# A change to a kernel

A Trainium2 kernel in Tile for eight cores. Each change is traced through the code before it is run; then its result is given, and at the end why.

## The inputs

From the reference program:

~~~python
D_MODEL = 1024
BATCH = 1
SEQ = 1024
DEPTH = 1
DEC_BATCH = 1
DEC_SEQ = 512
PAST_LEN = 128
A_HEADS = 8
A_HEAD_DIM = 128
A_WIDTH = A_HEADS * A_HEAD_DIM
B_WIDTH = D_MODEL
CONV_WIDTH = 3
CHUNK = 64
EPS = 1e-6
F_MIN = 1e-20
SPLIT_WIDTHS = (A_WIDTH, A_WIDTH, A_WIDTH, A_WIDTH, A_WIDTH, B_WIDTH, B_WIDTH, B_WIDTH, B_WIDTH, D_MODEL, D_MODEL)
PROJ_WIDTH = sum(SPLIT_WIDTHS)
SPLIT_POINTS = tuple(sum(SPLIT_WIDTHS[:j + 1]) for j in range(len(SPLIT_WIDTHS) - 1))
kernel_name = "hgrn2_shortconv_gated_hybrid_encoder"
_drawn_inputs = setup_float32
def setup_float32(seed: int = 0) -> dict:
    key = jax.random.key(0)
    ks = jax.random.split(key, 14)
    f32 = jnp.float32
    nrm = jax.random.normal
    return {
        "x_prompt": nrm(ks[0], (BATCH, SEQ, D_MODEL), f32),
        "x_sample": nrm(ks[1], (DEC_BATCH, DEC_SEQ, D_MODEL), f32),
        "norm_g": 1.0 + 0.05 * nrm(ks[2], (DEPTH, D_MODEL), f32),
        "w_in": nrm(ks[3], (DEPTH, D_MODEL, PROJ_WIDTH), f32) * (D_MODEL ** -0.5),
        "lb_fwd": 1.0 + 0.1 * nrm(ks[4], (DEPTH, A_WIDTH), f32),
        "lb_bwd": 1.0 + 0.1 * nrm(ks[5], (DEPTH, A_WIDTH), f32),
        "hnorm_g": 1.0 + 0.05 * nrm(ks[6], (DEPTH, A_WIDTH), f32),
        "conv_w": nrm(ks[7], (DEPTH, CONV_WIDTH, B_WIDTH), f32) * (CONV_WIDTH ** -0.5),
        "conv_b": 0.02 * nrm(ks[8], (DEPTH, B_WIDTH), f32),
        "w_a": nrm(ks[9], (DEPTH, A_WIDTH, D_MODEL), f32) * (A_WIDTH ** -0.5),
        "w_b": nrm(ks[10], (DEPTH, B_WIDTH, D_MODEL), f32) * (B_WIDTH ** -0.5),
        "w_o": nrm(ks[11], (DEPTH, D_MODEL, D_MODEL), f32) * (D_MODEL ** -0.5),
        "final_g": 1.0 + 0.05 * nrm(ks[12], (D_MODEL,), f32),
    }
def setup_float32(seed=0):
    import zlib
    import numpy as np
    out = dict(_drawn_inputs(seed))
    spreads = {}
    factors = {'hnorm_g': 3.718, 'conv_b': 8.0}
    for name, (base, spread) in spreads.items():
        noise = np.random.default_rng([zlib.crc32(name.encode()), seed]).standard_normal(out[name].shape)
        drawn = base * np.exp(spread * noise) if base else spread * noise
        out[name] = __import__('jax').numpy.asarray(drawn.astype(out[name].dtype))
    for name, factor in factors.items():
        out[name] = (out[name] * factor).astype(out[name].dtype)
    return out
def setup_inputs():
    return {k: jnp.asarray(v).astype(jnp.bfloat16) for k, v in setup_float32(0).items()}
~~~

## The kernel

This version passes the check below.

~~~python
from contextlib import ExitStack
import ml_dtypes
import numpy as np
import concourse.bass as bass
from concourse import mybir
BF = mybir.dt.bfloat16
F32 = mybir.dt.float32
U8 = mybir.dt.uint8
ACT = mybir.ActivationFunctionType
ALU = mybir.AluOpType
ENG = mybir.EngineType
D = 1024
KT = 8
EPS = 1e-6
F_MIN = 1e-20
LEVELS = (1, 2, 4, 8, 16, 32, 64)
ALL = [list(range(8))]
S_Q, S_FF, S_FB, S_I, S_ZA, S_CB, S_CC, S_CX, S_ZB = range(9)
def input_shard_spec():
    return {}
def _ap(t, off, dims):
    a = t[:]
    return bass.AP(a.tensor, a.offset + off, [list(a.ap[0])] + [list(d) for d in dims])
def kernel(tc, ins, outs):
    nc = tc.nc
    pid = nc.sync.partition_id()
    gpid = nc.gpsimd.partition_id()
    masks_np = np.zeros((128, 5, 128), np.uint8)
    s_i = np.arange(128)[:, None]
    t_i = np.arange(128)[None, :]
    for li, b in enumerate(LEVELS[:5]):
        masks_np[:, li, :] = ((s_i // b) ^ 1) == (t_i // b)
    masks_d = nc.inline_tensor(masks_np, name="lvl_masks")
    ident_d = nc.inline_tensor(np.eye(128, dtype=ml_dtypes.bfloat16), name="ident_c")
    pair_d = nc.inline_tensor(((s_i % 64) == (t_i % 64)).astype(np.float32), name="pair_c")
    groups = [(0, 0), (0, 512), (1, 0)]
    xin = (ins["x_prompt"], ins["x_sample"])
    with ExitStack() as es:
        cp = es.enter_context(tc.sbuf_pool(name="const", bufs=1))
        wp = es.enter_context(tc.sbuf_pool(name="work", bufs=2))
        pp = es.enter_context(tc.psum_pool(name="ps", bufs=2))
        es.enter_context(tc.manual_schedule(engines={ENG.PE, ENG.Activation, ENG.DVE, ENG.Pool, ENG.SP}))
        def scr(name):
            return wp.tile([128, 512], BF, name=name, tag="scr", bufs=7)
        def sc_tile(shape):
            return pp.tile(shape, F32, name="sc", bufs=2)
        def after(engine, tile_ap, dep_ap):
            engine.tensor_copy(tile_ap, dep_ap)
        xo_p = cp.tile([128, D], BF, name="xo_p")
        xo_s = cp.tile([64, D], BF, name="xo_s")
        for b in range(2):
            nc.sync.dma_start(out=xo_p[b * 64:(b + 1) * 64], in_=xin[0][0, bass.ds(pid * 64 + b * 512, 64), :])
        nc.sync.dma_start(out=xo_s[:], in_=xin[1][0, bass.ds(pid * 64, 64), :])
        gb = cp.tile([128, D], BF, name="gb")
        nc.scalar.dma_start(out=gb[:], in_=ins["norm_g"][0].unsqueeze(0).to_broadcast([128, D]))
        ident = cp.tile([128, 128], BF, name="ident")
        nc.scalar.dma_start(out=ident[:], in_=ident_d[:, :])
        wv = ins["w_in"][0].rearrange("(k p) (s c) -> p k s c", p=128, s=11)
        w9 = [cp.tile([128, KT, 128], BF, name=f"w9_{s}", tag=f"w9_{s}") for s in range(9)]
        def load_w9(s):
            nc.sync.dma_start(out=w9[s][:], in_=wv[:, :, s, bass.ds(pid * 128, 128)])
        ones = cp.tile([128, 128], BF, name="ones")
        neghalf = cp.tile([128, 4], F32, name="neghalf")
        warm = cp.tile([128, 4], BF, name="warm")
        nc.vector.memset(neghalf[:], -0.5)
        nc.vector.memset(ones[:], 1.0)
        nc.scalar.activation(warm[:], neghalf[:], ACT.Sigmoid)
        w_g = [cp.tile([128, KT, D], BF, name=f"w_g{h}", tag=f"big{h}") for h in range(2)]
        wgv = ins["w_in"][0].rearrange("(k p) c -> p k c", p=128)
        NE = 4
        for h in range(2):
            nc.sync.dma_start(out=w_g[0][:, h * 4:h * 4 + 4, :NE * 128], in_=wgv[:, h * 4:h * 4 + 4, 9 * D:9 * D + NE * 128])
        load_w9(S_Q)
        hme = cp.tile([128, KT, 192], BF, name="hme")
        hT = [cp.tile([128, KT, 512], BF, name=f"hT{g}", tag=f"hT{g}") for g in range(3)]
        own = ((xo_p, 128, 0), (xo_s, 64, 128))
        xn = [wp.tile([128, D], BF, name="xn_p", tag="y1p", bufs=1), wp.tile([128, D], BF, name="xn_s", tag="y1s", bufs=1)]
        for j, (xo, n, off) in enumerate(own):
            ss = wp.tile([128, 1], F32, name="ss", bufs=2)
            junk = wp.tile([128, D], BF, name="junk", bufs=1)
            nc.scalar.activation(junk[:n], xo[:n], ACT.Square, accum_out=ss[:n])
            nc.vector.tensor_tensor(xn[j][:n], xo[:n], gb[:n], ALU.mult)
            ms = wp.tile([128, 1], F32, name="ms", bufs=2)
            nc.vector.tensor_scalar(ms[:n], ss[:n], 1.0 / D, EPS, ALU.mult, ALU.add)
            rs = wp.tile([128, 1], F32, name="rs", bufs=2)
            nc.gpsimd.tensor_tensor(rs[:n], ms[:n], neghalf[:n, 0:1], ALU.pow)
            nc.vector.tensor_scalar(xn[j][:n], xn[j][:n], rs[:n], None, ALU.mult)
            tp = pp.tile([128, KT, n], BF, name="tp", bufs=1) if j == 0 else pp.tile([128, KT, n], BF, name="sc", bufs=2)
            for k in range(KT):
                nc.tensor.transpose(tp[:, k, :], xn[j][:n, k * 128:(k + 1) * 128], ident[:n, :n])
            nc.vector.tensor_copy(hme[:, 0:4, off:off + n], tp[:, 0:4, :])
            nc.scalar.activation(hme[:, 4:8, off:off + n], tp[:, 4:8, :], ACT.Copy)
        after(nc.vector, w9[S_FF][:, 0, 0:1], hme[:, 0, 0:1])
        for s in (S_FF, S_FB, S_I):
            load_w9(s)
        masks = cp.tile([128, 5, 128], U8, name="masks")
        nc.sync.dma_start(out=masks[:], in_=masks_d[:, :, :])
        gates = [cp.tile([128, 16, 128], BF, name="gt_p"), cp.tile([128, 16, 64], BF, name="gt_s")]
        NT = (128, 64)
        OFF = (0, 128)
        def pj(shape):
            return pp.tile(shape, F32, name="pj", bufs=3)
        def u_gate(j, m0, nm):
            ps = pj([128, nm, NT[j]])
            for h in range(nm):
                m = m0 + h
                for k in range(KT):
                    nc.tensor.matmul(ps[:, h, :], w_g[m // 8][:, k, (m % 8) * 128:(m % 8 + 1) * 128],
                                     hme[:, k, OFF[j]:OFF[j] + NT[j]], start=(k == 0), stop=(k == KT - 1))
            nc.scalar.activation(gates[j][:, m0:m0 + nm, :], ps[:], ACT.Sigmoid)
        with tc.collective(replica_groups=ALL, shared_outs=[h[:] for h in hT], sems=3) as cc:
            def bc(g):
                return cc.remote_dma_broadcast_einops(hT[g][:], hme[:, :, g * 64:(g + 1) * 64], remote_sem=cc.sems[g],
                                                      repeat="R p k t -> S p k (R t)")
            i0 = bc(0)
            u_gate(0, 0, 4)
            u_gate(1, 0, 4)
            hold = cp.tile([128, 4], BF, name="hold")
            nc.gpsimd.tensor_copy(hold[:, 0:1], gates[1][:, 0, 0:1])
            i1 = bc(1)
            i2 = bc(2)
            cc.wait_inc(cc.sems[0], i0, acquire=[hT[0][:]])
            cc.wait_inc(cc.sems[1], i1, acquire=[hT[1][:]])
            cc.wait_inc(cc.sems[2], i2, acquire=[hT[2][:]])
        after(nc.vector, w9[S_CX][:, 0, 0:1], hT[0][:, 0, 0:1])
        for s in (S_CX, S_CC, S_CB):
            load_w9(s)
        for h in range(2):
            nc.sync.dma_start(out=w_g[0][:, h * 4:h * 4 + 4, NE * 128:], in_=wgv[:, h * 4:h * 4 + 4, 9 * D + NE * 128:10 * D])
        hg = cp.tile([128, 1], F32, name="hg")
        cw = cp.tile([128, 3], F32, name="cw")
        cb = cp.tile([128, 1], F32, name="cb")
        nc.gpsimd.dma_start(out=cw[:], in_=ins["conv_w"][0].rearrange("t c -> c t")[bass.ds(gpid * 128, 128), :])
        nc.gpsimd.dma_start(out=cb[:], in_=ins["conv_b"][0, bass.ds(gpid * 128, 128)].rearrange("(p o) -> p o", o=1))
        nc.gpsimd.dma_start(out=hg[:], in_=ins["hnorm_g"][0, bass.ds(gpid * 128, 128)].rearrange("(p o) -> p o", o=1))
        for k in range(0, KT, 2):
            nc.sync.dma_start(out=w_g[1][:, k:k + 2], in_=wgv[:, k:k + 2, 10 * D:])
        for s in (S_ZB, S_ZA):
            load_w9(s)
        w_t = {}
        for n in ("w_b", "w_a"):
            w_t[n] = cp.tile([128, KT, D], BF, name=n)
            wd = ins[n][0].rearrange("(k p) c -> p k c", p=128)
            for k in range(0, KT, 2):
                nc.sync.dma_start(out=w_t[n][:, k:k + 2], in_=wd[:, k:k + 2])
        pair = cp.tile([128, 128], F32, name="pair")
        nc.sync.dma_start(out=pair[:], in_=pair_d[:, :])
        xs2 = cp.tile([128, 512], BF, name="xs2")
        for h in range(2):
            nc.sync.dma_start(out=xs2[h * 64:(h + 1) * 64], in_=xin[1][0, bass.ds(pid * 64, 64), h * 512:(h + 1) * 512])
        def proj(g, s):
            ps = pj([128, 512])
            for k in range(KT):
                nc.tensor.matmul(ps[:], w9[s][:, k, :], hT[g][:, k, :], start=(k == 0), stop=(k == KT - 1))
            return ps
        q_sb, Q, K, DL, v_sb, A, Ktok = {}, {}, {}, {}, {}, {}, {}
        def u_q(g):
            q_sb[g] = cp.tile([128, 512], BF, name=f"q{g}")
            nc.scalar.activation(q_sb[g][:], proj(g, S_Q)[:], ACT.Copy, scale=128.0 ** -0.5)
            Q[g] = cp.tile([128, 2, 512], BF, name=f"Q{g}")
            K[g] = cp.tile([128, 2, 512], BF, name=f"K{g}")
            DL[g] = {1: wp.tile([128, 2, 512], F32, name="D_1", bufs=2)}
        def u_f(g, s, di, ki):
            ps = proj(g, s)
            d = DL[g][1][:, di, :]
            nc.scalar.activation(d, ps[:], ACT.Sigmoid)
            nc.scalar.activation(K[g][:, ki, :], ps[:], ACT.Sigmoid, scale=-1.0)
            nc.vector.tensor_scalar(d, d, F_MIN, None, ALU.max)
            nc.vector.tensor_tensor(Q[g][:, di, :], q_sb[g][:], d, ALU.mult)
        def u_v(g):
            ps = pj([128, 4, 128])
            for i in range(4):
                for k in range(KT):
                    nc.tensor.matmul(ps[:, i, :], hT[g][:, k, i * 128:(i + 1) * 128], w9[S_I][:, k, :],
                                     start=(k == 0), stop=(k == KT - 1))
            v_sb[g] = cp.tile([128, 4, 128], BF, name=f"v{g}")
            nc.scalar.activation(v_sb[g][:], ps[:], ACT.Copy)
        cu = [cp.tile([128, 1026], BF, name="cu_p"), cp.tile([128, 514], BF, name="cu_s")]
        for seq, n in ((0, 1024), (1, 512)):
            nc.vector.memset(cu[seq][:, 0:1], 0.0)
            nc.vector.memset(cu[seq][:, n + 1:n + 2], 0.0)
        cx, cv = {}, {}
        ub = cp.tile([128, 8, 192], BF, name="ub")
        ua = [cp.tile([128, 8, 128], BF, name="ua_p"), cp.tile([128, 8, 64], BF, name="ua_s")]
        sza = {}
        def u_cx(g):
            cx[g] = scr("cx")
            nc.scalar.activation(cx[g][:], proj(g, S_CX)[:], ACT.Copy)
        def u_cc(g):
            seq, t0 = groups[g]
            nc.vector.tensor_tensor(cu[seq][:, 1 + t0:513 + t0], proj(g, S_CC)[:], cx[g][:], ALU.mult)
        def u_cb(g):
            seq, t0 = groups[g]
            u = cu[seq]
            t1 = wp.tile([128, 512], F32, name="cv1", bufs=1)
            nc.scalar.activation(t1[:], u[:, t0 + 1:t0 + 513], ACT.Identity, bias=cb[:], scale=cw[:, 1:2])
            nc.vector.scalar_tensor_tensor(t1[:], u[:, t0:t0 + 512], cw[:, 0:1], t1[:], ALU.mult, ALU.add)
            t3 = scr("cv3")
            nc.vector.scalar_tensor_tensor(t3[:], u[:, t0 + 2:t0 + 514], cw[:, 2:3], t1[:], ALU.mult, ALU.add)
            ps = proj(g, S_CB)
            cv[g] = scr("cv4")
            nc.vector.tensor_tensor(cv[g][:], ps[:], t3[:], ALU.mult)
        def u_zb(g):
            ps = proj(g, S_ZB)
            sg = scr("szb")
            nc.scalar.activation(sg[:], ps[:], ACT.Silu)
            r = lambda a: a.rearrange("p (a b) -> p a b", b=64)
            nc.vector.tensor_tensor(ub[:, :, g * 64:(g + 1) * 64], r(cv[g][:]), r(sg[:]), ALU.mult)
        def u_za(g):
            sza[g] = cp.tile([128, 512], BF, name=f"sza{g}")
            nc.scalar.activation(sza[g][:], proj(g, S_ZA)[:], ACT.Silu)
        def t_diag(g):
            kk = scr("kk")
            nc.vector.tensor_tensor(kk[:], K[g][:, 0, :], K[g][:, 1, :], ALU.add)
            sc = sc_tile([128, 4, 128])
            for c in range(4):
                sl = slice(c * 128, (c + 1) * 128)
                nc.tensor.matmul(sc[:, c, :], kk[:, sl], q_sb[g][:, sl], start=True, stop=True)
            A[g] = cp.tile([128, 4, 128], BF, name=f"A{g}")
            nc.scalar.activation(A[g][:], sc[:], ACT.Copy)
            d_next(g, 1)
        def d_next(g, b):
            nb = 512 // b
            nxt = wp.tile([128, 2, nb // 2], F32, name=f"D_{2 * b}", bufs=2 if b < 64 else 3)
            v = DL[g][b][:].rearrange("p d (j two) -> p d j two", two=2)
            nc.vector.tensor_tensor(nxt[:], v[:, :, :, 0], v[:, :, :, 1], ALU.mult)
            DL[g][2 * b] = nxt
        def t_level(g, li):
            b = LEVELS[li]
            nb = 512 // b
            sc = sc_tile([128, 4, 128])
            for c in range(4):
                for p in range(2):
                    o = c * 128 + (1 - p) * b
                    nc.tensor.matmul(_ap(sc, o, [[2 * b, 64 // b], [1, b]]), K[g][:, p, c * 128:(c + 1) * 128],
                                     _ap(Q[g], (1 - p) * 512 + o, [[2 * b, 64 // b], [1, b]]), start=True, stop=True)
            dd = [[512 + b, 2], [2 * b, nb // 2], [1, b]]
            qm = _ap(DL[g][b], 1, [[nb - 1, 2], [2, nb // 2], [0, b]])
            km = _ap(DL[g][b], nb + 1, [[-(nb + 1), 2], [2, nb // 2], [0, b]])
            nc.vector.tensor_tensor(_ap(Q[g], 0, dd), _ap(Q[g], 0, dd), qm, ALU.mult)
            nc.gpsimd.tensor_tensor(_ap(K[g], 0, dd), _ap(K[g], 0, dd), km, ALU.mult)
            if b < 64:
                d_next(g, 2 * b)
            if b <= 16:
                nc.vector.copy_predicated(A[g][:], masks[:, li, :].unsqueeze(1).to_broadcast([128, 4, 128]), sc[:])
            else:
                for i in range(128 // b):
                    rows = slice(i * b, (i + 1) * b)
                    cols = slice((i ^ 1) * b, ((i ^ 1) + 1) * b)
                    nc.scalar.activation(A[g][rows, :, cols], sc[rows, :, cols], ACT.Copy)
        def t_ktok(g):
            kt = pp.tile([128, 8, 128], BF, name="tp", bufs=1)
            for p in range(2):
                for c in range(4):
                    nc.tensor.transpose(kt[:, p * 4 + c, :], K[g][:, p, c * 128:(c + 1) * 128], ident[:])
            Ktok[g] = wp.tile([128, 8, 128], BF, name="Ktok", bufs=2)
            nc.scalar.activation(Ktok[g][:], kt[:], ACT.Copy)
        o_ps, S = {}, {}
        def t_av(g):
            o_ps[g] = pp.tile([128, 4, 128], F32, name="o", bufs=2)
            for c in range(4):
                nc.tensor.matmul(o_ps[g][:, c, :], v_sb[g][:, c, :], A[g][:, c, :], start=(c == 0), stop=False,
                                 skip_group_check=True)
        prevS = {}
        def t_state(g, p, first, last):
            t = sc_tile([128, 4, 128])
            order = list(range(4)) if p == 0 else list(range(3, -1, -1))
            if last:
                order_kv = order[:-1]
            else:
                order_kv = order
            for c in order_kv:
                nc.tensor.matmul(t[:, c, :], Ktok[g][:, p * 4 + c, :], v_sb[g][:, c, :], start=True, stop=True)
            if first:
                prevS[p] = None
            for c in order:
                S[g, c, p] = prevS[p]
                if c not in order_kv:
                    break
                new = wp.tile([128, 128], BF, name=f"S{p}", bufs=8)
                if prevS[p] is None:
                    nc.vector.tensor_copy(new[:], t[:, c, :])
                else:
                    nc.vector.scalar_tensor_tensor(new[:], prevS[p][:], DL[g][128][:, 1 - p, c:c + 1], t[:, c, :],
                                                   ALU.mult, ALU.add)
                prevS[p] = new
        def t_inter(g):
            todo = [(c, p) for c in range(4) for p in range(2) if S[g, c, p] is not None]
            for n, (c, p) in enumerate(todo):
                nc.tensor.matmul(o_ps[g][:, c, :], S[g, c, p][:], Q[g][:, 1 - p, c * 128:(c + 1) * 128], start=False,
                                 stop=(n == len(todo) - 1), skip_group_check=True)
        ot, dg = {}, {}
        def t_o1(g):
            o = o_ps[g]
            sq = scr("sq")
            nc.scalar.activation(sq[:], o[:].rearrange("p a b -> p (a b)"), ACT.Square)
            ot[g] = scr("ot")
            nc.vector.scalar_tensor_tensor(ot[g][:], o[:].rearrange("p a b -> p (a b)"), hg[:], sza[g][:], ALU.mult, ALU.mult)
            sp = sc_tile([128, 4])
            for c in range(4):
                nc.tensor.matmul(sp[:, c:c + 1], sq[:, c * 128:(c + 1) * 128], ones[:, 0:1], start=True, stop=True)
            ms = wp.tile([128, 4], F32, name="oms")
            nc.vector.tensor_scalar(ms[:], sp[:], 1.0 / 128, EPS, ALU.mult, ALU.add)
            rs = wp.tile([128, 4], F32, name="ors")
            nc.gpsimd.tensor_tensor(rs[:], ms[:], neghalf[:], ALU.pow)
            dg[g] = scr("dg")
            nc.vector.tensor_tensor(dg[g][:].rearrange("p (a b) -> p a b", a=4), ident[:].unsqueeze(1).to_broadcast([128, 4, 128]),
                                    rs[:].unsqueeze(2).to_broadcast([128, 4, 128]), ALU.mult)
        def t_o2(g):
            rb = sc_tile([128, 512])
            nc.tensor.matmul(rb[:], ones[:], dg[g][:], start=True, stop=True)
            dst = ua[0][:, :, g * 64:(g + 1) * 64] if g < 2 else ua[1][:]
            r = lambda a: a.rearrange("p (a b) -> p a b", b=64)
            nc.vector.tensor_tensor(dst, r(ot[g][:]), r(rb[:]), ALU.mult)
        ra = [cp.tile([128, 8, 128], BF, name="ra_p", tag="w9_0"), cp.tile([128, 8, 64], BF, name="ra_s", tag="w9_1")]
        rbp = cp.tile([128, 8, 192], BF, name="rb")
        for f in (u_q, lambda g: u_f(g, S_FF, 1, 0), lambda g: u_f(g, S_FB, 0, 1), u_v):
            f(0)
        P = 2.1
        units = []
        for g in (1, 2):
            units += [(P, lambda g=g: u_q(g)), (P, lambda g=g: u_f(g, S_FF, 1, 0)), (P, lambda g=g: u_f(g, S_FB, 0, 1)),
                      (P, lambda g=g: u_v(g))]
        for g in range(3):
            units += [(P, lambda g=g: u_cx(g)), (P, lambda g=g: u_cc(g))]
        gu = [(2.1, lambda m=m: u_gate(0, m, 4)) for m in (4, 8, 12)] + [(1.05, lambda m=m: u_gate(1, m, 4)) for m in (4, 8, 12)]
        for g in range(3):
            units += [(P, lambda g=g: u_cb(g)), gu[g]]
        units += gu[3:]
        units += [(P, lambda g=g: u_zb(g)) for g in range(3)] + [(P, lambda g=g: u_za(g)) for g in range(3)]
        clock = [0.0]
        def fill(until):
            while units and clock[0] + units[0][0] / 2 < until:
                c, f = units.pop(0)
                f()
                clock[0] += c
        STEP = 2.4
        now = 0.0
        extra = {
            8: [lambda: t_ktok(0)], 9: [lambda: t_av(0)], 10: [lambda: t_state(0, 0, True, False)],
            16: [lambda: t_ktok(1)], 17: [lambda: t_av(1)], 18: [lambda: t_state(1, 1, True, False)],
            19: [lambda: t_state(1, 0, False, True)], 20: [lambda: t_state(0, 1, False, True)],
            21: [lambda: t_inter(0), lambda: t_inter(1)],
        }
        for i in range(24):
            g, l = divmod(i, 8)
            if l == 0:
                t_diag(g)
            else:
                t_level(g, l - 1)
            for f in extra.get(i, ()):
                f()
            now += STEP
            fill(now)
        fill(1e9)
        w_t["w_o"] = [cp.tile([128, 4, D], BF, name=f"w_o{h}", tag=f"hT{h}") for h in range(2)]
        wod = ins["w_o"][0].rearrange("(k p) c -> p k c", p=128)
        for h in range(2):
            for k in range(0, 4, 2):
                nc.sync.dma_start(out=w_t["w_o"][h][:, k:k + 2], in_=wod[:, h * 4 + k:h * 4 + k + 2])
        fg = cp.tile([128, D], BF, name="fg", tag="w9_5")
        nc.sync.dma_start(out=fg[:], in_=ins["final_g"][:].unsqueeze(0).to_broadcast([128, D]))
        fgs = cp.tile([128, 512], BF, name="fgs", tag="w9_6")
        for h in range(2):
            nc.sync.dma_start(out=fgs[h * 64:(h + 1) * 64],
                              in_=ins["final_g"][h * 512:(h + 1) * 512].unsqueeze(0).to_broadcast([64, 512]))
        tb = [cp.tile([128, KT, 128], BF, name="tb_p", tag="w9_2"), cp.tile([128, KT, 64], BF, name="tb_s", tag="w9_3")]
        mg = [cp.tile([128, KT, 128], BF, name="mg_p", tag="w9_4"), cp.tile([128, KT, 64], BF, name="mg_s", tag="w9_7")]
        def u_pb(j, m0, nm):
            n = NT[j]
            ps = pj([128, nm, n])
            for h in range(nm):
                m = m0 + h
                for k in range(KT):
                    nc.tensor.matmul(ps[:, h, :], w_t["w_b"][:, k, m * 128:(m + 1) * 128], rbp[:, k, OFF[j]:OFF[j] + n],
                                     start=(k == 0), stop=(k == KT - 1))
            nc.vector.tensor_tensor(tb[j][:, m0:m0 + nm, :], ps[:], gates[j][:, 8 + m0:8 + m0 + nm, :], ALU.mult)
        def u_pa(j, m0, nm):
            n = NT[j]
            ps = pj([128, nm, n])
            for h in range(nm):
                m = m0 + h
                for k in range(KT):
                    nc.tensor.matmul(ps[:, h, :], w_t["w_a"][:, k, m * 128:(m + 1) * 128], ra[j][:, k, :],
                                     start=(k == 0), stop=(k == KT - 1))
            t = scr("mt")
            tv = _ap(t, 0, [[n, nm], [1, n]])
            nc.vector.tensor_tensor(tv, ps[:], gates[j][:, m0:m0 + nm, :], ALU.mult)
            nc.vector.tensor_tensor(mg[j][:, m0:m0 + nm, :], tv, tb[j][:, m0:m0 + nm, :], ALU.add)
        wo = lambda k, sl: w_t["w_o"][k // 4][:, k % 4, sl]
        yall = [cp.tile([128, 8, D], BF, name="yall_p", tag="big0"), cp.tile([128, 8, 512], BF, name="yall_s", tag="big1")]
        y = [cp.tile([128, D], BF, name="y_p", tag="w9_8"), cp.tile([128, 512], BF, name="y_s")]
        with tc.collective(replica_groups=ALL, shared_outs=[ra[0][:], ra[1][:], rbp[:]], sems=3) as cc:
            def send(dst, src, i):
                return cc.remote_dma_broadcast_einops(dst[:], src[:], remote_sem=cc.sems[i], rearrange="R p S f -> S p R f")
            i_b = send(rbp, ub, 0)
            t_ktok(2)
            t_o1(0)
            t_o1(1)
            t_av(2)
            t_state(2, 0, True, True)
            t_state(2, 1, True, True)
            t_o2(0)
            t_o2(1)
            i_p = send(ra[0], ua[0], 1)
            t_inter(2)
            cc.wait_inc(cc.sems[0], i_b, acquire=[rbp[:]])
            u_pb(0, 0, 4)
            t_o1(2)
            u_pb(0, 4, 4)
            t_o2(2)
            i_s = send(ra[1], ua[1], 2)
            u_pb(1, 0, 8)
            cc.wait_inc(cc.sems[1], i_p, acquire=[ra[0][:]])
            cc.wait_inc(cc.sems[2], i_s, acquire=[ra[1][:]])
        u_pa(0, 0, 4)
        u_pa(0, 4, 4)
        y1 = wp.tile([128, D], F32, name="y1p", tag="y1p", bufs=1)
        ssq = wp.tile([128, 2], F32, name="ssq")
        for h in range(2):
            sl = slice(h * 512, (h + 1) * 512)
            ps = pj([128, 512])
            for k in range(KT):
                nc.tensor.matmul(ps[:], mg[0][:, k, :], wo(k, sl), start=(k == 0), stop=(k == KT - 1))
            nc.vector.tensor_tensor(y1[:, sl], ps[:], xo_p[:, sl], ALU.add)
            jk = scr("jk")
            nc.scalar.activation(jk[:], y1[:, sl], ACT.Square, accum_out=ssq[:, h:h + 1])
        u_pa(1, 0, 4)
        u_pa(1, 4, 4)
        st = wp.tile([128, 1], F32, name="st")
        nc.vector.tensor_tensor(st[:], ssq[:, 0:1], ssq[:, 1:2], ALU.add)
        nc.vector.tensor_scalar(st[:], st[:], 1.0 / D, EPS, ALU.mult, ALU.add)
        rs = wp.tile([128, 1], F32, name="yrs")
        nc.gpsimd.tensor_tensor(rs[:], st[:], neghalf[:, 0:1], ALU.pow)
        nc.vector.scalar_tensor_tensor(y[0][:], y1[:], rs[:], fg[:], ALU.mult, ALU.mult)
        ps = pj([128, 512])
        for k in range(KT):
            for h in range(2):
                nc.tensor.matmul(ps[h * 64:(h + 1) * 64], mg[1][:, k, :], wo(k, slice(h * 512, (h + 1) * 512)),
                                 start=(k == 0), stop=(k == KT - 1))
        with tc.collective(replica_groups=ALL, shared_outs=[yall[0][:], yall[1][:]], sems=2) as cc:
            i0 = cc.remote_dma_broadcast_einops(yall[0][:], y[0][:], remote_sem=cc.sems[0], repeat="R p f -> S p R f")
            y1s = wp.tile([128, 512], F32, name="y1s", tag="y1s", bufs=1)
            nc.vector.tensor_tensor(y1s[:], ps[:], xs2[:], ALU.add)
            ssq = wp.tile([128, 1], F32, name="ssqs")
            jk = scr("jk")
            nc.scalar.activation(jk[:], y1s[:], ACT.Square, accum_out=ssq[:])
            sp = sc_tile([128, 1])
            nc.tensor.matmul(sp[:], pair[:], ssq[:], start=True, stop=True)
            st = wp.tile([128, 1], F32, name="sts")
            nc.vector.tensor_scalar(st[:], sp[:], 1.0 / D, EPS, ALU.mult, ALU.add)
            rs = wp.tile([128, 1], F32, name="yrss")
            nc.gpsimd.tensor_tensor(rs[:], st[:], neghalf[:, 0:1], ALU.pow)
            nc.vector.scalar_tensor_tensor(y[1][:], y1s[:], rs[:], fgs[:], ALU.mult, ALU.mult)
            i1 = cc.remote_dma_broadcast_einops(yall[1][:], y[1][:], remote_sem=cc.sems[1], repeat="R p f -> S p R f")
            cc.wait_inc(cc.sems[0], i0, acquire=[yall[0][:]])
            for b in range(2):
                nc.sync.dma_start(out=outs[0][0, b * 512:(b + 1) * 512].rearrange("(r p) f -> p r f", p=64),
                                  in_=yall[0][b * 64:(b + 1) * 64])
            cc.wait_inc(cc.sems[1], i1, acquire=[yall[1][:]])
            for h in range(2):
                nc.sync.dma_start(out=outs[1][0, :, h * 512:(h + 1) * 512].rearrange("(r p) f -> p r f", p=64),
                                  in_=yall[1][h * 64:(h + 1) * 64])
~~~

## The check

Each version is built for the chip and then run in the instruction-level simulator with its race detector on. The run must end, and the outputs must be finite and agree with the reference within bounds. A version can fail by a data race, a semaphore race, a deadlock, NaN or inf, wrong values, a read of memory that it has not written, or a refusal by the build. The simulator fills memory that was never written with NaN and refuses most reads of bytes that still belong to an earlier tile. Tile gives a tile its slot at its first write; tiles of one tag take their slots in the order in which the code first writes them, while other ready work may be reordered; a deadlock over slots is found when the kernel is built. The race detector takes semaphore waits and drains, with what follows from them, as order. Queue order serves between TensorE's matmuls and transposes, except in the row-tile case below; on another engine it does not order a compute instruction's write after an earlier compute instruction's read, whatever the distance. It also counts as data races, when nothing orders them, two engines on one PSUM bank and 32-partition quadrant, reads included; two matmuls from different row tiles of one tiling mode into one bank and quadrant; and two Pool instructions in which different Q7 cores both read or both write the same 16 partitions, the cores being counted from each operand's start partition. A wait on an engine's compute instruction covers its earlier compute instructions. Most reads of SBUF or PSUM bytes last written under another tensor's name are refused, padding included.

## Change 1, to the kernel above

~~~diff
--- before.py
+++ after.py
@@ -165,8 +165,8 @@
             d = DL[g][1][:, di, :]
             nc.scalar.activation(d, ps[:], ACT.Sigmoid)
             nc.scalar.activation(K[g][:, ki, :], ps[:], ACT.Sigmoid, scale=-1.0)
-            nc.vector.tensor_scalar(d, d, F_MIN, None, ALU.max)
-            nc.vector.tensor_tensor(Q[g][:, di, :], q_sb[g][:], d, ALU.mult)
+            nc.vector.scalar_tensor_tensor(Q[g][:, di, :], d, F_MIN, q_sb[g][:], ALU.max, ALU.mult)
+            nc.gpsimd.tensor_scalar(d, d, F_MIN, None, ALU.max)
         def u_v(g):
             ps = pj([128, 4, 128])
             for i in range(4):
@@ -194,7 +194,7 @@
             u = cu[seq]
             t1 = wp.tile([128, 512], F32, name="cv1", bufs=1)
             nc.scalar.activation(t1[:], u[:, t0 + 1:t0 + 513], ACT.Identity, bias=cb[:], scale=cw[:, 1:2])
-            nc.vector.scalar_tensor_tensor(t1[:], u[:, t0:t0 + 512], cw[:, 0:1], t1[:], ALU.mult, ALU.add)
+            nc.gpsimd.scalar_tensor_tensor(t1[:], u[:, t0:t0 + 512], cw[:, 0:1], t1[:], ALU.mult, ALU.add)
             t3 = scr("cv3")
             nc.vector.scalar_tensor_tensor(t3[:], u[:, t0 + 2:t0 + 514], cw[:, 2:3], t1[:], ALU.mult, ALU.add)
             ps = proj(g, S_CB)
@@ -316,31 +316,27 @@
         rbp = cp.tile([128, 8, 192], BF, name="rb")
         for f in (u_q, lambda g: u_f(g, S_FF, 1, 0), lambda g: u_f(g, S_FB, 0, 1), u_v):
             f(0)
-        P = 2.1
-        units = []
-        for g in (1, 2):
-            units += [(P, lambda g=g: u_q(g)), (P, lambda g=g: u_f(g, S_FF, 1, 0)), (P, lambda g=g: u_f(g, S_FB, 0, 1)),
-                      (P, lambda g=g: u_v(g))]
-        for g in range(3):
-            units += [(P, lambda g=g: u_cx(g)), (P, lambda g=g: u_cc(g))]
-        gu = [(2.1, lambda m=m: u_gate(0, m, 4)) for m in (4, 8, 12)] + [(1.05, lambda m=m: u_gate(1, m, 4)) for m in (4, 8, 12)]
-        for g in range(3):
-            units += [(P, lambda g=g: u_cb(g)), gu[g]]
-        units += gu[3:]
-        units += [(P, lambda g=g: u_zb(g)) for g in range(3)] + [(P, lambda g=g: u_za(g)) for g in range(3)]
-        clock = [0.0]
-        def fill(until):
-            while units and clock[0] + units[0][0] / 2 < until:
-                c, f = units.pop(0)
-                f()
-                clock[0] += c
-        STEP = 2.4
-        now = 0.0
+        U = lambda f, g: [lambda: f(g)]
+        pr = lambda g: U(u_q, g) + [lambda: u_f(g, S_FF, 1, 0), lambda: u_f(g, S_FB, 0, 1)] + U(u_v, g)
+        cxc = lambda g: U(u_cx, g) + U(u_cc, g)
+        units = (pr(1) + cxc(0) + cxc(1) + U(u_cb, 0) + U(u_cb, 1) + pr(2) + cxc(2) + U(u_cb, 2) + U(u_za, 0) + U(u_za, 1)
+                 + U(u_zb, 0) + U(u_zb, 1) + U(u_zb, 2) + U(u_za, 2))
+        sec = es.enter_context(ExitStack())
+        box = {}
+        def enter():
+            box["cc"] = sec.enter_context(tc.collective(replica_groups=ALL, shared_outs=[ra[0][:], ra[1][:], rbp[:]], sems=3))
+        def send(dst, src, i):
+            cc = box["cc"]
+            box[i] = cc.remote_dma_broadcast_einops(dst[:], src[:], remote_sem=cc.sems[i], rearrange="R p S f -> S p R f")
+        def arrive(dst, i):
+            box["cc"].wait_inc(box["cc"].sems[i], box[i], acquire=[dst[:]])
         extra = {
             8: [lambda: t_ktok(0)], 9: [lambda: t_av(0)], 10: [lambda: t_state(0, 0, True, False)],
-            16: [lambda: t_ktok(1)], 17: [lambda: t_av(1)], 18: [lambda: t_state(1, 1, True, False)],
-            19: [lambda: t_state(1, 0, False, True)], 20: [lambda: t_state(0, 1, False, True)],
-            21: [lambda: t_inter(0), lambda: t_inter(1)],
+            16: [lambda: t_ktok(1), enter], 17: [lambda: t_av(1), lambda: t_state(1, 1, True, False)],
+            18: [lambda: t_state(1, 0, False, True)], 19: [lambda: t_state(0, 1, False, True)],
+            20: [lambda: t_inter(0), lambda: t_inter(1)],
+            21: [lambda: t_o1(0), lambda: t_o1(1)], 22: [lambda: t_o2(0), lambda: t_o2(1)],
+            23: [lambda: send(rbp, ub, 0), lambda: send(ra[0], ua[0], 1)],
         }
         for i in range(24):
             g, l = divmod(i, 8)
@@ -350,9 +346,8 @@
                 t_level(g, l - 1)
             for f in extra.get(i, ()):
                 f()
-            now += STEP
-            fill(now)
-        fill(1e9)
+            if units:
+                units.pop(0)()
         w_t["w_o"] = [cp.tile([128, 4, D], BF, name=f"w_o{h}", tag=f"hT{h}") for h in range(2)]
         wod = ins["w_o"][0].rearrange("(k p) c -> p k c", p=128)
         for h in range(2):
@@ -390,31 +385,25 @@
         wo = lambda k, sl: w_t["w_o"][k // 4][:, k % 4, sl]
         yall = [cp.tile([128, 8, D], BF, name="yall_p", tag="big0"), cp.tile([128, 8, 512], BF, name="yall_s", tag="big1")]
         y = [cp.tile([128, D], BF, name="y_p", tag="w9_8"), cp.tile([128, 512], BF, name="y_s")]
-        with tc.collective(replica_groups=ALL, shared_outs=[ra[0][:], ra[1][:], rbp[:]], sems=3) as cc:
-            def send(dst, src, i):
-                return cc.remote_dma_broadcast_einops(dst[:], src[:], remote_sem=cc.sems[i], rearrange="R p S f -> S p R f")
-            i_b = send(rbp, ub, 0)
-            t_ktok(2)
-            t_o1(0)
-            t_o1(1)
-            t_av(2)
-            t_state(2, 0, True, True)
-            t_state(2, 1, True, True)
-            t_o2(0)
-            t_o2(1)
-            i_p = send(ra[0], ua[0], 1)
-            t_inter(2)
-            cc.wait_inc(cc.sems[0], i_b, acquire=[rbp[:]])
-            u_pb(0, 0, 4)
-            t_o1(2)
-            u_pb(0, 4, 4)
-            t_o2(2)
-            i_s = send(ra[1], ua[1], 2)
-            u_pb(1, 0, 8)
-            cc.wait_inc(cc.sems[1], i_p, acquire=[ra[0][:]])
-            cc.wait_inc(cc.sems[2], i_s, acquire=[ra[1][:]])
+        t_ktok(2)
+        u_gate(0, 4, 4)
+        t_av(2)
+        t_state(2, 0, True, True)
+        t_state(2, 1, True, True)
+        u_gate(0, 8, 4)
+        t_inter(2)
+        t_o1(2)
+        u_gate(0, 12, 4)
+        t_o2(2)
+        arrive(rbp, 0)
+        send(ra[1], ua[1], 2)
+        arrive(ra[0], 1)
+        u_pb(0, 0, 4)
+        u_pb(0, 4, 4)
         u_pa(0, 0, 4)
         u_pa(0, 4, 4)
+        arrive(ra[1], 2)
+        sec.close()
         y1 = wp.tile([128, D], F32, name="y1p", tag="y1p", bufs=1)
         ssq = wp.tile([128, 2], F32, name="ssq")
         for h in range(2):
@@ -425,14 +414,19 @@
             nc.vector.tensor_tensor(y1[:, sl], ps[:], xo_p[:, sl], ALU.add)
             jk = scr("jk")
             nc.scalar.activation(jk[:], y1[:, sl], ACT.Square, accum_out=ssq[:, h:h + 1])
-        u_pa(1, 0, 4)
-        u_pa(1, 4, 4)
         st = wp.tile([128, 1], F32, name="st")
         nc.vector.tensor_tensor(st[:], ssq[:, 0:1], ssq[:, 1:2], ALU.add)
         nc.vector.tensor_scalar(st[:], st[:], 1.0 / D, EPS, ALU.mult, ALU.add)
         rs = wp.tile([128, 1], F32, name="yrs")
         nc.gpsimd.tensor_tensor(rs[:], st[:], neghalf[:, 0:1], ALU.pow)
         nc.vector.scalar_tensor_tensor(y[0][:], y1[:], rs[:], fg[:], ALU.mult, ALU.mult)
+        u_gate(1, 4, 4)
+        u_gate(1, 8, 4)
+        u_gate(1, 12, 4)
+        u_pb(1, 0, 4)
+        u_pb(1, 4, 4)
+        u_pa(1, 0, 4)
+        u_pa(1, 4, 4)
         ps = pj([128, 512])
         for k in range(KT):
             for h in range(2):
~~~

### Trace

1. The hunks, in order.
 - `u_f`: the DVE clamp and multiply become one DVE `scalar_tensor_tensor` into `Q`, then a Pool `tensor_scalar` on `d` (half of `D_1`).
 - `u_cb`: the middle tap moves from DVE to Pool, on `cv1` and `cu`.
 - Unit list: one unit per trip replaces the clock. `extra` is rewritten, and the second collective (`ra`, `rbp`, 3 sems) is entered at trip 16.
 - Loop: `if units: units.pop(0)()` replaces `fill`.
 - Tail: the second section is unrolled into code that ends with `sec.close()`. Gate units move here, and `u_pa(0)` moves inside the section.
 - Output: `u_gate(1,...)`, `u_pb(1,...)` and `u_pa(1,...)` move after `y[0]`.

2. `u_f` arithmetic. The new line gives `max(d, F_MIN) * q`, the same product as before. `d` is fp32 SBUF, `q_sb` is bf16 SBUF and `Q` is bf16 SBUF, all starting at partition 0, so the Trainium skill's hang over two inputs in different quadrants does not arise. Does anything read an unclamped `d`? Its next readers are `d_next(g, 1)` in `t_diag` and the `qm`/`km` reads in `t_level`, all later in the code. The Pool write conflicts with an earlier DVE read and precedes these reads on the same tile, so Tile orders both. Values are unchanged.

3. Pool operands. `tensor_scalar` on `d` is SBUF in and out; `ps` is never an operand. In `u_cb`, `t1`, `u` and `cw[:, 0:1]` are all SBUF, so the PSUM ban is not touched. `cw` is written by a gpsimd DMA well before. Do the cores share partitions wrongly? Every operand starts at partition 0 with 128 partitions, so each core stays on its own sixteen. Pool later reads `D_1` in `t_level` through `km`, again on the same core's partitions, and the tile dependency is tracked. Whether the Pool engine accepts `scalar_tensor_tensor` with a per-partition scalar is something the Trainium skill does not say; a small doubt remains.

4. `cv1` has one slot. ACT writes `t1`, Pool rewrites it in place elementwise, and DVE reads it into `t3`. The next `u_cb` writes a new `t1` after that release. No cycle forms.

5. Unit indices. The list has 4+2+2+1+1+4+2+1+2+3+1 = 23 entries against 24 trips, so all run. Trips 0-3: `pr(1)`. 4-7: `cx0, cc0, cx1, cc1`. 8, 9: `cb0, cb1`. 10-13: `pr(2)`. 14-16: `cx2, cc2, cb2`. 17, 18: `za0, za1`. 19-21: `zb0, zb1, zb2`. 22: `za2`. Trip 23 finds an empty list and the guard holds.

6. Producers before consumers. `t_diag(1)` at trip 8 follows `pr(1)`, which ends at 3; `t_diag(2)` at 16 follows `pr(2)`, which ends at 13. `u_cb(0)` reads `u[:, 2:514]`, whose column 513 comes from `cc1` at trip 7, before trip 8. `u_cb(1)` reads up to column 1025, the memset edge. `t_o1(0)` and `t_o1(1)` at 21 use `sza` from 17 and 18. `t_o1(2)` in the tail uses `sza[2]` from 22. `send(rbp, ub, 0)` at 23 follows all of `zb`, and `send(ra[0], ua[0], 1)` follows `t_o2` at 22. No unwritten bytes are read.

7. State recurrence. `t_state(1, 1)` at 17 follows `t_ktok(1)` at 16. `t_state(1, 0)` at 18 takes `prevS[0]` from trip 10. `t_state(0, 1)` at 19 takes `prevS[1]` from 17. `t_inter(0)` and `t_inter(1)` at 20 have every `S` entry. Each `S` tag has 4+3+3 = 10 tiles over 8 slots; the ninth is written in `t_state(2, ...)`, after the trip 20 reads. `Ktok` has two slots: tile 2 needs tile 0 or tile 1 released, last read at 19 and 18. `o` has two slots: `t_av(2)` needs `o_ps[0]`, released by `t_o1(0)` at 21. `D_1` of group 2, written at 11, needs group 0's, last read at trip 1.

8. Tag `scr`, seven slots, is the tightest. First writes: kk0, cx0, cx1, kk1, cv3_0, cv4_0, cv3_1, cv4_1, cx2, kk2, cv3_2, cv4_2, szb0, szb1, then sq0, ot0, dg0, sq1, ot1, dg1, szb2. Could `szb0` be starved? When it is written, only cv4_0, cv4_1 and cv4_2 must be live. At trip 21, cv4_2, ot0, dg0, ot1 and dg1 are live plus `sq1`, which makes six; `szb2` then makes at most cv4_2+4+1 = 6 once `sq1` is released. Seven suffice if a slot is taken from whichever is free.
 If slots rotated strictly, `szb0` (13th) would need cv4_0 (6th), which is read only by the multiply after `szb0`: a deadlock. The slot allocator is described as drawing from a free pool, so the count of live tiles decides and the cycle does not form. This remains the main residual risk.

9. PSUM. `sc` 2 + `tp` 1 + `pj` 3 + `o` 2 = 8 banks, unchanged. `t_level` releases its `sc` before the `extra` items of that trip need one. `t_o1` uses one `sc` tile, read by `ms`, so two suffice. `o_ps` accumulates between `t_av` and `t_inter` with nothing else written to its bank.

10. Entering the collective at trip 16. `ra[0]` has tag `w9_0` and `ra[1]` has tag `w9_1`. The last readers are `u_q(2)` at 10 and `u_f(2, S_FF)` at 11, both earlier in code, so the slots can be freed before peers may write. `rbp` has its own space. Would an entry before trip 11 have been fatal? It does not occur. What `enter`, the sends and the waits call is library code; the printed order is consistent.

11. Waits in the section. Sends 0 and 1 are issued at 23; `arrive(rbp, 0)` needs only peers' send 0, which depends on no later wait. `send(ra[1], ua[1], 2)` follows `t_o2(2)`, and the Pool `pow` of `t_o1(2)` is queued ahead of `arrive(rbp, 0)`. `arrive(ra[0], 1)` precedes `u_pa(0, ...)`, and `arrive(rbp, 0)` precedes `u_pb`. `arrive(ra[1], 2)` precedes `sec.close()`, and `u_pa(1)` comes later. Three waits remain for three sends, one semaphore each. No later write touches `ub` or `ua`.

12. Gates. `gates[0]` 0:4 is early; 4, 8 and 12 are written in the tail before `u_pb(0, ...)` reads 8:16 and `u_pa(0, ...)` reads 0:8. `gates[1]` 4, 8 and 12 are written before `u_pb(1, ...)`. `w_g` (tags `big0`, `big1`) is last read by `u_gate(1, 12, 4)`, before the last collective claims `yall`. `u_pb(1, 0, 4)` and `(1, 4, 4)` cover the eight rows formerly done at once.

13. Reused weights. `w_o` takes `hT0` and `hT1` after the loop, when `u_zb` and `u_za` have read them. `tb`, `mg`, `fg`, `fgs` and `y` take `w9_2` to `w9_8`, all last read by trip 22.

14. Weighing. No race, unmatched wait or changed value was found. The riskiest new access is the peers' write into `ra` after the early `enter`; it closes on `units`, which puts `pr(2)` at trips 10-13, before 16. Left over are the `scr` slot policy (D) and the Pool `scalar_tensor_tensor` legality (H), neither of which the printed lines turn into a fault. The forecast is a pass.

Verdict before the run: it passes the check (chance of passing: 77 in 100).

### Result

The version was refused by the build.

~~~text
ValueError: I-643: Engine Pool is invalid for TensorScalarPtr instruction. Must be DVE. A scalar_tensor_tensor runs only on the Vector engine (DVE), and the compiler refuses the program. Use nc.vector.scalar_tensor_tensor
~~~

## Trying a fix

Steps 3 and 14 left exactly this legality open. The refused instruction, `TensorScalarPtr` on Engine Pool, is `nc.gpsimd.scalar_tensor_tensor` on `t1` in `u_cb`, the only such Pool call. The message demands DVE, so that moved line is the fault; the new `scalar_tensor_tensor` in `u_f` already runs there.

~~~diff
--- before.py
+++ after.py
@@ -195,5 +195,5 @@
             t1 = wp.tile([128, 512], F32, name="cv1", bufs=1)
             nc.scalar.activation(t1[:], u[:, t0 + 1:t0 + 513], ACT.Identity, bias=cb[:], scale=cw[:, 1:2])
-            nc.gpsimd.scalar_tensor_tensor(t1[:], u[:, t0:t0 + 512], cw[:, 0:1], t1[:], ALU.mult, ALU.add)
+            nc.vector.scalar_tensor_tensor(t1[:], u[:, t0:t0 + 512], cw[:, 0:1], t1[:], ALU.mult, ALU.add)
             t3 = scr("cv3")
             nc.vector.scalar_tensor_tensor(t3[:], u[:, t0 + 2:t0 + 514], cw[:, 2:3], t1[:], ALU.mult, ALU.add)
~~~

DVE accepts this form, and the line is then the one that passed before the change, with no new tile. What the refusal may hide is the seven `scr` slots under the new order, the Pool clamp in `u_f`, and the longer section that starts at trip 16. Counted by live tiles, at most seven `scr` tiles are held, and every last reader of `w9_0` and `w9_1` comes before `enter`. A pass is likelier than not. Chance of passing: 76 in 100.

The patched version passed the check.

The run confirms that the refusal came from the tap in `u_cb`. It also shows that the new unit order, the Pool clamp in `u_f` and the early section pass together, though the patched version was not run on a chip. The patch cures the fault and adds no order of its own. It gives up one part of the change, the tap's move to Pool.

## Why change 1 failed

The build's message states the deciding rule: a `scalar_tensor_tensor` runs only on DVE, whatever its operands. Shapes, slots and order play no part; what is refused is this instruction on Pool. Before the change the same operation stood on `nc.vector`, and that engine is what protected it. The other Pool instruction that the change adds, `nc.gpsimd.tensor_scalar(d, d, F_MIN, None, ALU.max)`, is accepted in the patched version.

On a chip. The build refuses this version, so no program exists and nothing reaches a chip.

The trace in hindsight. Step 3 went wrong. It reached the exact instruction, checked that the operands lie in SBUF and that the cores stay on their own partitions, and then left the engine question as "a small doubt remains". Legal operands were allowed to stand in for a legal opcode. The printed code gave a warning: every other `scalar_tensor_tensor`, in `u_f`, the last tap of `u_cb`, `t_state`, `t_o1` and the final norms, is issued on `nc.vector`, while the Pool arithmetic before the change is plain `tensor_tensor` and `tensor_copy`. That pattern does not prove the rule, but it left the new pairing without support, and step 14 still ranked it beside slot policy as residue.

Step 1 misnames the tap that moves: the middle tap, `cw[:, 1:2]`, stays in the ACT instruction, and the one that goes to Pool is the first, `cw[:, 0:1]`. Step 8's list of first writes in `scr` is incomplete: it omits the tail's `sq`, `ot`, `dg` of group 2, `mt` and `jk`. The patched version keeps the same seven-slot tag and passes, so the deadlock that step 8 feared under strict rotation does not arise.

To carry over. When a change moves an instruction to another engine, check the opcode against that engine as well as its operands: `scalar_tensor_tensor` on Pool is refused, while `tensor_scalar` and `tensor_tensor` are accepted there in the forms that this kernel uses.
